# A change to a kernel

A Trainium2 kernel in raw Bass. Each change is traced through the code before it is run; then its result is given, and at the end why.

## The inputs

From the reference program:

~~~python
D_MODEL = 1024
BATCH = 1
SEQ = 1024
DEPTH = 1
MEM_LEN = 256
HEAD_DIM = 64
MIX_WIDTH = D_MODEL
DA_WIDTH = MIX_WIDTH // 2
SB_WIDTH = MIX_WIDTH - DA_WIDTH
DA_HEADS = DA_WIDTH // (2 * HEAD_DIM)
DA_V = 2 * HEAD_DIM
SB_HEADS = SB_WIDTH // HEAD_DIM
DA_Q_COLS = DA_HEADS * 2 * HEAD_DIM
DA_K_COLS = DA_HEADS * 2 * HEAD_DIM
DA_V_COLS = DA_HEADS * DA_V
SB_COLS = SB_HEADS * HEAD_DIM
IN_COLS = DA_Q_COLS + DA_K_COLS + DA_V_COLS + 3 * SB_COLS
ROT_DIM = HEAD_DIM // 4
ROPE_THETA = 500000.0
X_HEADS = 4
X_HEAD_DIM = D_MODEL // X_HEADS
D_FF = 4 * D_MODEL
Q_BLOCK = 128
EPS = 1e-6
MIX_WIDTH_2 = D_MODEL
ATTN_WIDTH = MIX_WIDTH_2 // 2
ATTN_Q_HEADS = ATTN_WIDTH // HEAD_DIM
ATTN_KV_HEADS = 2
KV_WIDTH = ATTN_KV_HEADS * HEAD_DIM
WINDOW = 128
ATTN_BLOCK = 128
RWKV_WIDTH = MIX_WIDTH_2 // 4
RWKV_HEADS = RWKV_WIDTH // HEAD_DIM
DECAY_LORA = 64
ICLR_LORA = 64
RWKV_LN_EPS = 64e-5
GLA_VAL_WIDTH = MIX_WIDTH_2 // 4
GLA_HEADS = 4
GLA_KEY_WIDTH = GLA_VAL_WIDTH // 2
def setup_inputs(seed=0):
    out = dict(first_inputs(seed))
    for name, value in second_inputs(seed + 1).items():
        if name != "x":
            out[name + "_2"] = value
    return out
def setup_inputs(seed=0):
    import zlib
    import numpy as np
    out = dict(_drawn_inputs(seed))
    spreads = {}
    factors = {'lambda_k1': 3.172,
     'lambda_q2': 3.367,
     'g_subln': 4.938,
     'g_cross': 8.0,
     'g_mem': 8.0,
     'g_mlp': 3.213,
     'norm_post_2': 4.094,
     'attn_sinks_2': 8.0,
     'rwkv_mu_w_2': 8.0,
     'rwkv_mu_a_2': 3.406,
     'rwkv_w2_2': 2.9,
     'rwkv_a0_2': 7.812,
     'rwkv_k_k_2': 11.116,
     'rwkv_k_a_2': 4.223,
     'rwkv_ln_w_2': 5.723,
     'rwkv_ln_b_2': 36.663,
     'gla_gk_b_2': 4.56,
     'gla_norm_w_2': 7.051}
    for name, (base, spread) in spreads.items():
        noise = np.random.default_rng([zlib.crc32(name.encode()), seed]).standard_normal(out[name].shape)
        drawn = base * np.exp(spread * noise) if base else spread * noise
        out[name] = __import__('jax').numpy.asarray(drawn.astype(out[name].dtype))
    for name, factor in factors.items():
        out[name] = (out[name] * factor).astype(out[name].dtype)
    return out
~~~

## The kernel

This version passes the check below. Parts that the changes do not touch are left out, as marked.

~~~python
import concourse.bass as bass
from concourse import mybir
from concourse.alu_op_type import AluOpType as ALU
from contextlib import ExitStack
import numpy as np
P = 128
D = 1024
T = 1024
KC = D // P
NT = T // P
HALF = 512
MEM = 256
# ... lines 13 to 15 left out
UNITS = 8
CREDIT = 2
PAD = 8
# ... lines 19 to 86 left out
def program(nc, xT_d, memT_d, pos_d, vec_d, const_d, bias_d, lora_d, w_d, out_d):
    F = mybir.dt.float32
    R = mybir.dt.float32r
# ... lines 90 to 93 left out
    with ctx:
# ... lines 95 to 102 left out
        def S(name):
            if name not in sems:
                sems[name] = ctx.enter_context(nc.semaphore(name))
            return sems[name]
        PS = ctx.enter_context(nc.psum_tensor("PS", [P, 8 * HALF], F))
        def bank(b, n=1):
            return PS[:, b * HALF:(b + n) * HALF]
        const = sb("const", [P, NCONST])
        vec = sb("vec", [P, NVEC])
        def cst(name):
            o, n = CONST[name]
            return const[:, o:o + n]
# ... lines 115 to 119 left out
        hT, uT, yT = h_all[:, :, PAD:PAD + T], u_all[:, :, :], y_all[:, :, :]
        NS = 4
        w_raw = sb("w_raw", [P, 2, D])
        w_hi, w_lo = sb("w_hi", [P, 2, D], R), sb("w_lo", [P, 2, D], R)
# ... lines 124 to 128 left out
        arena, arena_r = arena_t[:, :], arena_rt[:, :]
        def U(k, lo=0, hi=T):
            return uT[:, k, PAD + lo:PAD + hi]
        def pair(high, low):
            return lambda k, lo, hi: (high(k, lo, hi), low(k, lo, hi))
        def in_u(k, lo, hi):
            return u_r[:, k, PAD + lo:PAD + hi]
        def in_h(k, lo, hi):
            return h_r[:, k, PAD + lo:PAD + hi]
        def in_y(k, lo, hi):
            return y_r[:, k, lo:hi]
# ... lines 140 to 143 left out
        def high(e, out, x):
            return e.activation(out, x, ACT.Copy)
        def low(e, out, x, hi_part):
            return e.tensor_tensor(out, x, hi_part.bitcast(F), ALU.subtract)
# ... lines 148 to 150 left out
            def take(self, n):
                self.at += n
                assert self.at <= 17472, self.at
                return arena[:, self.at - n:self.at]
        def W(g, k):
            return w_hi[:, g % 2, k * P:(k + 1) * P], w_lo[:, g % 2, k * P:(k + 1) * P]
        w_in = [S("w_in0"), S("w_in1")]
        UNIT_MAIN = 3 * UNITS
# ... lines 159 to 168 stand in the diff
            if what == "next q":
                pool.wait_ge(S("proj_mm"), PROJ * u + 8)
                split_panel(pool, 3 * u + 3, 0, 3 * u + 3, 0)
            else:
# ... lines 173 to 181 stand in the diff
        NB = 6 * HALF
        NATURAL = [(k, h) for k in range(KC) for h in range(2)]
        FIRST_BY_HALF = [(0, 0), (1, 0), (0, 1), (1, 1)] + NATURAL[4:]
        LAST_BY_HALF = NATURAL[:-4] + [(6, 0), (7, 0), (6, 1), (7, 1)]
        NORM_SQUARES = {"mix": [(k, h) for h in range(2) for k in range(KC)], "mem": [(k, 0) for k in range(KC)], "x": NATURAL,
                        "mlp": LAST_BY_HALF, "fin": [(k + KC * x, h) for k, h in LAST_BY_HALF for x in range(2)], "post": LAST_BY_HALF}
        NORM_ADDS = {n: [] if n == "mix" else [(k, h) for k, h in NORM_SQUARES[n] if k % KC] for n in NORM_SQUARES}
        for _h in range(2):
            NORM_ADDS["fin"].insert(NORM_ADDS["fin"].index((2 * KC - 1, _h)) + 1, ("both", _h))
# ... lines 191 to 193 left out
        def norm_at(table, n, item):
            names = list(table)
            return sum(len(table[x]) for x in names[:names.index(n)]) + table[n].index(item) + 1
        def norm_cols(n, h):
            return slice(h * HALF, (h + 1) * HALF) if n != "mem" else slice(0, MEM)
        def norm_square(act, n, k, h, src, scale=1.0):
            act.activation(norm_sq[n](k)[:, norm_cols(n, h)], src, ACT.Square, scale=scale).then_inc(S("norm_sq_ready"), 1)
# ... lines 201 to 213 left out
        def norm_pe(pe, n, h):
            if n == "fin1":
                pe.wait_ge(S("norm_added"), norm_at(NORM_ADDS, "fin", ("both", h)))
                src, at = norm_sq["fin"](0), NB
            elif n == "fin":
                pe.wait_ge(S("norm_added"), norm_at(NORM_ADDS, n, ("both", h)))
                src, at = norm_sq["fin"](KC), 4 * HALF
            else:
                pe.wait_ge(S("norm_added"), norm_at(NORM_ADDS, n, (KC - 1, h)))
                src, at = norm_sq[n](0), NB
            c = norm_cols(n, h)
            pe.matmul(PS[:, at + c.start:at + c.stop], cst("ones"), src[:, c], start=True, stop=True).then_inc(S("norm_summed"), 1)
# ... lines 226 to 231 left out
        def norm_root(act, n, h, rs):
# ... lines 233 to 239 left out
            act.activation(rs[:, c], rs[:, c], ACT.Exp, scale=-0.5).then_inc(S("norm_rstd"), 1)
        def norm_ready(n, h):
            return S("norm_rstd"), norm_at(NORM_ROOTS, n, h)
# ... lines 243 to 245 left out
        def split_from(n):
            names = list(SPLIT_PIECES)
            return sum(SPLIT_PIECES[x] for x in names[:names.index(n)])
        def split_ready(n, pieces=None):
            return S("split_low"), split_from(n) + (SPLIT_PIECES[n] if pieces is None else pieces)
        def wait_split(pe, n, h):
            return lambda k: pe.wait_ge(*split_ready(n, KC * h + k + 1))
        def split_cols(n, h):
            return (0, MEM) if n == "mem" else (h * HALF, (h + 1) * HALF)
        def split_act(act, n, h, src, hi_place, ready, ks=range(KC), shift=None):
            lo, hi = split_cols(n, h)
            for k in ks:
                for sem, v in ready(k):
                    act.wait_ge(sem, v)
                if shift is None:
                    high(act, hi_place(k, lo, hi), src(k, lo, hi)).then_inc(S("split_high"), 1)
                else:
                    act.activation(hi_place(k, lo, hi), src(k, lo, hi), ACT.Identity, bias=shift(k)).then_inc(S("split_high"), 1)
        def split_dve(dve, n, h, src, hi_place, lo_place, norm=None, shift=None, ks=range(KC + 1)):
            lo, hi = split_cols(n, h)
            for k in ks:
                if norm is not None and k < KC:
                    source, gain, rs, name = norm
                    if k == 0:
                        dve.wait_ge(*norm_ready(name, h))
                    dve.scalar_tensor_tensor(src(k, lo, hi), source(k, lo, hi), gain(k), rs[:, lo:hi], ALU.mult, ALU.mult)\
                       .then_inc(S("norm_out"), 1)
                if k >= 1:
                    dve.wait_ge(S("split_high"), split_from(n) + KC * h + k)
                    hi_part = hi_place(k - 1, lo, hi)
                    if shift is None:
                        low(dve, lo_place(k - 1, lo, hi), src(k - 1, lo, hi), hi_part).then_inc(S("split_low"), 1)
                    else:
                        dve.scalar_tensor_tensor(lo_place(k - 1, lo, hi), src(k - 1, lo, hi), shift(k - 1), hi_part.bitcast(F),
                                                 ALU.add, ALU.subtract).then_inc(S("split_low"), 1)
        def in_(t):
            return lambda k, lo, hi: t[:, k, lo:hi]
        def chunk_product(pe, g, b, x, h, width=T, ready=None, order=range(KC), free=None):
            w = min(width, HALF)
            for k in order:
                if ready is not None:
                    ready(k)
                f, m = product(pe, b[:, :w], W(g, k), x(k, h * HALF, h * HALF + w), k == order[0], k == order[-1])
                if k == order[0] and (h == 0 if free is None else free):
                    f.then_inc(S("weight_free"), 1)
            return m
        def panel_product(pe, n, g, banks, evac_from, x, width, ready, order):
            for h in range(max(1, width // HALF)):
                pe.wait_ge(S(n + "_evac"), evac_from + h)
                chunk_product(pe, g, banks[h], x, h, width, ready=ready(h) if ready else None, order=order)\
                    .then_inc(S("gemm_mm"), 1)
        GEMM_FROM = {"wo": 0, "xk": 16, "xv": 24, "xq": 32, "xo": 48, "out2": 64}
        def frees(pieces, q):
# ... lines 299 to 310 stand in the diff
            p, h = pieces[q]
            piece_done(dve, n, q)
            dst = hT[:, p, h * HALF:(h + 1) * HALF]
            dve.tensor_tensor(dst, dst, bank(q % 4), ALU.add).then_inc(S(n + "_evac"), 1)
        def gemm_banks(j, halves):
            return [bank((halves * j + h) % 4) for h in range(halves)]
        def gemm_pe(pe, n, g0, count, x, ready, width=T, order=range(KC)):
            halves = max(1, width // HALF)
            with loop(pe, count // NS) as i:
                for j in range(NS):
                    panel_in(pe, NS * i + (g0 + j))
                    panel_product(pe, n, g0 + j, gemm_banks(j, halves), halves * (NS * i + j) + 1, x, width,
                                  ready if j == 0 else None, order)
        def gemm_evac(e, n, count, width, one, done=0):
            halves = max(1, width // HALF)
            with loop(e, count // NS) as i:
                for j in range(NS):
                    for h in range(halves):
                        e.wait_ge(S("gemm_mm"), halves * (NS * i + j + done) + (GEMM_FROM[n] + h + 1))
                        one(i, j, h, gemm_banks(j, halves)[h][:, :min(width, HALF)])
        ar = Arena()
        raw = ar.take(6 * HALF).rearrange("p (c t) -> p c t", c=6)
# ... lines 333 to 355 left out
        def proj_pe(pe, u, c):
# ... lines 357 to 360 left out
            if what == "ada":
                pe.wait_ge(w_in[1], 48 * u + 16 * (h + 1))
                for k in range(KC):
                    m = pe.matmul(b[:, 0:1], w_raw[:, 1, k * P:(k + 1) * P], cact[:, k:k + 1], start=(k == 0), stop=(k == KC - 1))
            else:
                if h == 0:
                    panel_in(pe, 3 * u + UNIT_PANEL[what])
                m = chunk_product(pe, UNIT_PANEL[what], b, u_mix, h, ready=wait_split(pe, "mix", h) if first else None,
                                  free=(h == 1) if first and what == "k" else None)
            m.then_inc(S("proj_mm"), 1)
        def proj_act(act, u, c):
            act.wait_ge(S("proj_mm"), PROJ * u + c + 1)
            what, h = (FIRST_CHUNKS if isinstance(u, int) else CHUNKS)[c]
            if what == "ada":
                act.activation(ada[:, bass.ds(3 * u + h, 1)] if not isinstance(u, int) else ada[:, 3 * u + h:3 * u + h + 1],
                               bank(c % 2)[:, 0:1], ACT.Copy).then_inc(S("proj_evac"), 1)
# ... lines 377 to 381 left out
        def turn_tiles(pe, b, src, n=4):
# ... lines 383 to 451 left out
        def da_act(act, i):
            act.preload_act_table_set("natural_log_exp_and_others")
            act.wait_ge(S("v_turned"), i + 1)
            act.activation(Vh[:, :, :].rearrange("p t f -> p (t f)"), bank(6, 2), ACT.Copy).then_inc(S("v_ready"), 1)
# ... lines 456 to 463 left out
            def copy_turned(t, rd):
                n = min(4, t + 1 - 4 * rd) * P
                act.wait_ge(S("tr_ready"), 12 * i + rounds(t) + rd + 1)
                act.activation(wgtT[:, 4 * P * rd:4 * P * rd + n], bank(6)[:, :n], ACT.Copy).then_inc(S("tr_copied"), 1)
            def take_o(h):
                act.wait_ge(S("av_ready"), 8 * i + 4 * h + 4)
                act.activation(oT[:, h * HALF:(h + 1) * HALF], bank(7), ACT.Copy).then_inc(S("o_evac"), 1)
# ... lines 471 to 490 left out
            act.activation(osq, bank(6, 2), ACT.Ln, bias=cst("eps"), scale=1.0 / P).then_inc(S("olog_ready"), 1)
            act.wait_ge(S("olog_ready"), i + 2)
            act.activation(osq, osq, ACT.Exp, scale=-0.5).then_inc(S("orstd_ready"), 1)
        def da_dve(dve, i):
            for x, dst in enumerate((qh, kh)):
                src = raw[:, 2 * x:2 * x + 2, :].rearrange("p c t -> p (c t)")
                dve.wait_ge(S("rot_ready"), 2 * i + x + 1)
                dve.tensor_tensor(dst, src, cosT, ALU.mult).then_inc(S("rope_part"), 1)
# ... lines 499 to 549 left out
        def sb_pe(pe, j, last):
# ... lines 551 to 555 left out
            for s in range(SB_N + 2):
# ... lines 557 to 567 left out
                if 1 <= s <= SB_N:
# ... lines 569 to 578 left out
                    if n in SB_CARRY:
                        if n > SB_CARRY[0]:
                            pe.wait_ge(S("sb_decay"), len(SB_CARRY) * j + SB_CARRY.index(n))
# ... lines 582 to 599 left out
        def sb_act(act, j, last):
            act.preload_act_table_set("natural_log_exp_and_others")
            act.wait_ge(S("proj_evac"), PROJ * (j + 4) + 9)
            for dst, c in ((qh, 0), (kh, 2)):
                act.activation(dst, raw[:, c:c + 2, :].rearrange("p c t -> p (c t)"), ACT.Copy).then_inc(S("sb_qkv"), 1)
            act.wait_ge(S("v_turned"), j + 5)
            act.activation(Vh[:, :, :].rearrange("p t f -> p (t f)"), bank(6, 2), ACT.Copy).then_inc(S("sb_qkv"), 1)
# ... lines 607 to 609 left out
            for s in range(SB_N + 1):
                if s < SB_N:
# ... lines 612 to 616 left out
                    act.activation(sb_cols(ab, s), sb_cols(ab, s), ACT.Exp, scale=-1.0).then_inc(S("sb_exp"), 1)
                    act.wait_ge(S("sb_exp"), SB_N * j + s + 1)
                    act.activation(sb_cols(ab, s), sb_cols(ab, s), ACT.Ln, bias=1.0).then_inc(S("sb_ln"), 1)
                if s >= 1:
# ... lines 621 to 626 left out
                    if n in SB_CARRY:
# ... lines 628 to 631 left out
                        act.activation(Eb[:, n % 2, :hi - lo], bank(7)[:, :hi - lo], ACT.Exp, scale=-1.0).then_inc(S("sb_decay"), 1)
# ... lines 633 to 635 left out
            act.activation(yT[:, bass.ds(j + 4, 1), :].rearrange("p o t -> p (o t)") if not isinstance(j, int) else yT[:, j + 4, :],
                           acc, ACT.Copy).then_inc(S("sb_y_ready"), 1)
        def sb_dve(dve, j):
            for s in range(SB_N + 2):
                if s < SB_N:
                    kb, lo, hi, diag = sb_item(s)
                    dve.wait_ge(S("sb_ln"), SB_N * j + s + 1)
                    if s >= 2:
                        n = s - 2
                        dve.wait_ge(S("sb_e"), SB_N * j + n + 1)
                        if n in SB_CARRY:
                            dve.wait_ge(S("sb_total"), len(SB_CARRY) * j + SB_CARRY.index(n) + 1)
                    soft = dve.scalar_tensor_tensor(sb_cols(sp, s), sb_z(s), 0.0, sb_cols(ab, s), ALU.max, ALU.add)
                    if diag:
                        soft.then_inc(S("sb_soft"), 1)
                        dve.wait_ge(S("sb_soft"), len(SB_DIAG) * j + SB_DIAG.index(s) + 1)
                        d = sp[:, s % 2, :, :P]
                        dve.tensor_tensor(d, d, cst("sb_strict").unsqueeze(1).broadcast_to([P, 2, P]), ALU.mult).then_inc(S("sb_sp"), 1)
# ... lines 654 to 668 left out
        def sb_pool(pool, j, last):
            pool.wait_ge(S("sb_qkv"), 3 * j + 1)
            pool.sem_inc(S("sb_acc_zero"), 1)
# ... lines 672 to 676 left out
        mraw = ar.take(KC * MEM).rearrange("p (k t) -> p k t", k=KC)
        mT = ar.take(KC * MEM).rearrange("p (k t) -> p k t", k=KC)
        mem_split_high, mem_split_low = (in_(arena_r[:, x * KC * MEM:(x + 1) * KC * MEM].rearrange("p (k t) -> p k t", k=KC))
                                         for x in range(2))
        mem_split = pair(mem_split_high, mem_split_low)
        m_rs, x_rs = ar.take(MEM), pos_f
        KcT = ar.take(KC * MEM).rearrange("p (k t) -> p k t", k=KC)
        Vc = ar.take(2 * D).rearrange("p (t f) -> p t f", t=2)
        VcT = arena[:, ar.at:ar.at + KC * MEM].rearrange("p (k t) -> p k t", k=KC)
        qcT = ar.take(KC * T).rearrange("p (k t) -> p k t", k=KC)
# ... lines 687 to 715 stand in the diff
                        for q in range(2):
                            m = pe.transpose(bank(2 + t % 2)[:, (2 * kt + q) * P:(2 * kt + q + 1) * P],
                                             Px[:, t % 2, q, kt * P:(kt + 1) * P], cst("ident"))
                    m.then_inc(S("x_turned"), 1)
# ... lines 720 to 743 stand in the diff
                        act.activation(Px[:, s % 2, q, :], bank(s % 2)[:, q * MEM:(q + 1) * MEM], ACT.Exp,
                                       bias=nm[:, 2 * s + q:2 * s + q + 1], accum_out=el[:, 2 * s + q:2 * s + q + 1])\
# ... lines 746 to 752 stand in the diff
                    dve.wait_ge(S("x_scores"), 4 * i + s + 1)
                    dve.reduce_max(nm[:, 2 * s:2 * s + 2], bank(s % 2).rearrange("p (q t) -> p q t", q=2), AX,
                                   negate=True).then_inc(S("x_nmax"), 1)
                if 1 <= s <= 4:
                    t = s - 1
                    dve.wait_ge(S("x_exp"), 8 * i + 2 * t + 2)
                    dve.reciprocal(er[:, 2 * t:2 * t + 2], el[:, 2 * t:2 * t + 2]).then_inc(S("x_recip"), 1)
                    dve.wait_ge(S("x_recip"), 4 * i + t + 1)
# ... lines 761 to 772 stand in the diff
        rl = [t[:, x * HALF:(x + 1) * HALF] for t in (ar.take(T), pos_f) for x in range(2)]
        ul_r = arena_r[:, 0:KC * T].rearrange("p (k t) -> p k t", k=KC)
        hid_r = arena_r[:, KC * T:2 * KC * T].rearrange("p (k t) -> p k t", k=KC)
        f_rs = arena[:, 2 * KC * T:2 * KC * T + T]
        norm_sq["mlp"] = norm_sq["post"] = lambda k: hid[:, k, :]
        norm_sq["fin"] = lambda k: ul[:, KC - 1 - k, :] if k < KC else U(k - KC)
        u_mlp = pair(in_u, lambda k, lo, hi: ul_r[:, k, lo:hi])
        x_hid = pair(in_y, lambda k, lo, hi: hid_r[:, k, lo:hi])
        DOWN_LAST = LAST_BY_HALF
        def down_pieces(g):
            return DOWN_LAST if isinstance(g, int) and g == 3 else NATURAL
        def mlp_pe(pe, g, after={}):
            pieces = FIRST_BY_HALF + [(KC + p, h) for p, h in down_pieces(g)]
            for q in range(32):
                p, h = pieces[q]
                if min(x for x in range(32) if pieces[x][0] == p) == q:
# ... lines 789 to 793 left out
                ready = None
                if isinstance(g, int) and g == 0 and p < 2:
                    ready = wait_split(pe, "mlp", h)
                if q in (16, 17):
                    ready = lambda k, h=h: pe.wait_ge(S("hid_split"), 16 * g + FIRST_BY_HALF.index((k, h)) + 1)
                chunk_product(pe, p, bank(q % 4), u_mlp if q < 16 else x_hid, h, ready=ready, free=frees(pieces, q)).then_inc(S("mlp_mm"), 1)
                for n, part in after.get(q, ()):
                    norm_pe(pe, n, part)
        def mlp_act(act, g):
            for q in range(17):
# ... lines 804 to 808 left out
                if q >= 1:
# ... lines 810 to 812 left out
                    high(act, y_r[:, c, cols], hid[:, c, cols]).then_inc(S("hid_high"), 1)
        def mlp_dve(dve, g):
            for q in range(17):
# ... lines 816 to 819 left out
                if q >= 1:
# ... lines 821 to 823 left out
                    low(dve, hid_r[:, c, cols], hid[:, c, cols], y_r[:, c, cols]).then_inc(S("hid_split"), 1)
# ... lines 825 to 834 left out
        def p2_pe(pe, q):
# ... lines 836 to 841 left out
            m = chunk_product(pe, G2 + p, bank(P2_BANK[q]), u_two, h, ready=wait_split(pe, "u2", h) if p < 2 else None,
                              free=frees(P2_PIECES, q))
# ... lines 844 to 859 left out
        def p2_act(act, q):
# ... lines 861 to 863 left out
            func, scale = ACT.Copy, 1.0
            if p < 4:
                dst, scale = aq[:, p, cols], 0.125
# ... lines 867 to 870 left out
            elif p == 6:
                dst, scale = gq[:, cols], 32 ** -0.5
# ... lines 873 to 886 left out
            act.activation(dst, b, func, scale=scale).then_inc(S("p2_evac"), 1)
# ... lines 888 to 899 left out
        def swa_pe(pe):
# ... lines 901 to 905 left out
            for s in range(18):
                if s < 16:
# ... lines 908 to 910 left out
                    for c in range(2):
                        for par in range(2):
                            r = slice(64 * par, 64 * par + 64)
                            src = ak if par == g else akx
# ... lines 915 to 930 left out
                if 1 <= s <= 16:
# ... lines 932 to 935 left out
                    else:
                        pe.wait_ge(S("v_copied"), 5)
# ... lines 938 to 942 left out
        def swa_act(act):
            act.wait_ge(S("v_turned"), V_WINDOW)
            act.activation(av.rearrange("p t f -> p (t f)"), bank(4, 2), ACT.Copy).then_inc(S("v_copied"), 1)
            for s in range(17):
# ... lines 947 to 957 left out
                if s >= 1:
# ... lines 959 to 961 left out
                    act.activation(pTw[:, lo // P:2, :, :].rearrange("p k h q -> p (k h q)"), bank(4 + lo // P, 2 - lo // P),
                                   ACT.Copy).then_inc(S("sw_tcopied"), 1)
# ... lines 964 to 1011 left out
        def gla_pe(pe, between):
# ... lines 1013 to 1029 left out
            for l in range(LEVELS):
# ... lines 1031 to 1045 left out
                if l == 0:
                    pe.wait_ge(S("v_copied"), 9)
# ... lines 1048 to 1076 left out
        def gla_act(act, between):
            act.dma_start(g_lora, lora_d[:, T:T + 256]).then_inc(S("glora_in"), 16)
            act.wait_ge(S("v_turned"), V_LINEAR)
            for x in range(2):
                for h in range(2):
                    act.activation(gv[:, 4 * h:4 * h + 4, x * P:(x + 1) * P], bank(4 + 2 * x + h).rearrange("p (t f) -> p t f", t=4),
                                   ACT.Copy).then_inc(S("v_copied"), 1)
            act.wait_ge(S("glora_in"), 16)
            high(act, gl_hi, g_lora).then_inc(S("small_high"), 1)
            act.wait_ge(S("gl_down"), 1)
            act.activation(gt, PS[0:16, 0:T], ACT.Copy).then_inc(S("gl_down_taken"), 1)
# ... lines 1088 to 1093 left out
            act.activation(gtmp, gtmp, ACT.Exp, scale=-1.0).then_inc(S("gl_soft"), 1)
            act.wait_ge(S("gl_soft"), 3)
            act.activation(gtmp, gtmp, ACT.Ln, bias=1.0).then_inc(S("gl_soft"), 1)
            for l in range(1, LEVELS + 1):
                if l < LEVELS:
                    act.wait_ge(S("gl_diff"), l)
                    act.activation(lv[:, l % 2, :], lv[:, l % 2, :], ACT.Exp, scale=1.0 / 16).then_inc(S("gl_exp"), 1)
# ... lines 1101 to 1103 left out
            act.activation(g_k, g_k, ACT.Exp, scale=1.0 / 16).then_inc(S("gl_end_exp"), 1)
            act.activation(g_q, gb, ACT.Exp, scale=1.0 / 16).then_inc(S("gl_end_exp"), 1)
            act.activation(elast.unsqueeze(2), last_of, ACT.Exp, scale=1.0 / 16).then_inc(S("gl_end_exp"), 1)
            act.wait_ge(S("gl_kt"), 1)
            act.activation(gkt, bank(4, 2).rearrange("p (c f) -> p c f", c=CH), ACT.Copy).then_inc(S("gl_kt_taken"), 1)
# ... lines 1109 to 1113 left out
            for hp in range(2):
# ... lines 1115 to 1117 left out
                act.activation(gsq[:, hp, :], bank(4, 2), ACT.Ln, bias=cst("eps5"), scale=1.0 / 64).then_inc(S("gl_log"), 1)
                act.wait_ge(S("gl_log"), hp + 1)
                act.activation(gsq[:, hp, :], gsq[:, hp, :], ACT.Exp, scale=-0.5).then_inc(S("gl_rstd"), 1)
        def gla_dve(dve, between):
            dve.memset(rkv[:, :, 0:PAD], 0.0).then_inc(S("rkv_pad"), 1)
            dve.wait_ge(S("small_high"), SMALL_GK)
            low(dve, gl_lo, g_lora, gl_hi).then_inc(S("small_low"), 1)
# ... lines 1125 to 1151 left out
            for l in range(LEVELS):
                if 1 <= l < LEVELS - 1:
                    diff(l + 1)
                for half in range(2):
# ... lines 1156 to 1158 left out
                    for h in range(4):
                        dst = gA[:, h, 4 * half:4 * half + 4, :]
                        src = bank(h).rearrange("p (c t) -> p c t", c=4)
                        if l == 0:
                            dve.tensor_tensor(dst, src, cst("ident").unsqueeze(1).broadcast_to([P, 4, P]), ALU.mult)\
                               .then_inc(S("gl_taken"), 1)
                        else:
                            o = CONST["level"][0] + (l - 1) * P
                            mask = const[:, o:o + P].bitcast(I32).unsqueeze(1).broadcast_to([P, 4, P])
                            dve.copy_predicated(dst, mask, src).then_inc(S("gl_taken"), 1)
# ... lines 1169 to 1229 left out
        class Pair:
# ... lines 1231 to 1244 left out
            def bank(self, b, n=1):
                return bank(4 * self.p + b, n)
            def two(self, b, part):
# ... lines 1248 to 1286 left out
        def rw_pre_act(act):
            for h in range(2):
                act.wait_ge(S("lora_mm"), h + 1)
                act.activation(lt[0:64, h * HALF:(h + 1) * HALF], bank(h)[0:64, :], ACT.Tanh).then_inc(S("lora_out"), 1)
                act.activation(lt[64:128, h * HALF:(h + 1) * HALF], bank(h)[64:128, :], ACT.Copy).then_inc(S("lora_out"), 1)
        def rw_pre_dve(dve):
# ... lines 1293 to 1298 left out
            for x in range(6):
                if x >= 2:
                    dve.wait_ge(S("rkv_mixed"), x - 1)
                dve.tensor_tensor(mixd[x % 2], rkv[:, x, PAD - 1:PAD + T - 1], rkv[:, x, PAD:], ALU.subtract).then_inc(S("rkv_diff"), 1)
# ... lines 1303 to 1648 left out
        def y3_act(act, n):
# ... lines 1650 to 1652 left out
            high(act, in_h(k, lo, hi), yT[:, k, lo:hi]).then_inc(S("split_high"), 1)
        def y3_dve(dve, n):
            k, lo, hi = Y3[n]
            dve.wait_ge(S("split_high"), split_from("y3") + n + 1)
            low(dve, in_y(k, lo, hi), yT[:, k, lo:hi], in_h(k, lo, hi)).then_inc(S("split_low"), 1)
        def y3_ready(pe, h):
            return lambda k: pe.wait_ge(*split_ready("y3", max(n for n in range(len(Y3)) if Y3[n][0] == k and Y3[n][1] <= h * HALF) + 1))
# ... lines 1660 to 1666 left out
        def _(sync):
# ... lines 1668 to 1670 left out
            def load_panel(g, x):
                sync.dma_start(w_raw[:, x, :], w_d[bass.ds(g, 1), :, :].rearrange("o p n -> p (o n)")).then_inc(w_in[x], 16)
            with loop(sync, UNITS) as u:
                for s in range(3):
                    sync.wait_ge(S("w_split"), 3 * u + (s + CREDIT))
# ... lines 1676 to 1678 left out
            sync.wait_ge(S("w_split"), UNIT_MAIN + CREDIT)
# ... lines 1680 to 1682 left out
            with loop(sync, LATER // 2 - 1) as i:
                for x in range(2):
                    sync.wait_ge(S("w_split"), 2 * i + (UNIT_MAIN + CREDIT + x + 1))
# ... lines 1686 to 1692 left out
        def _(dve):
# ... lines 1694 to 1710 left out
            dve.tensor_scalar(ang, posf, cst("inv_freq"), None, ALU.mult).then_inc(S("ang_step"), 1)
# ... lines 1712 to 1734 left out
            dve.sem_inc(S("wo_evac"), 4)
            for h in range(2):
                split_dve(dve, "y1", h, in_(yT), in_u, in_y)
# ... lines 1738 to 1741 left out
            def add_wo(q):
                piece_add(dve, "wo", NATURAL, q)
                if q >= 3:
                    norm_add(dve, "x", *NATURAL[q - 1])
            for q in range(8):
                add_wo(q)
            split_dve(dve, "mem", 0, in_(mT), mem_split_high, mem_split_low, (in_(mraw), lambda k: vcol("g_mem", k), m_rs, "mem"))
            for q in range(8, 16):
                add_wo(q)
            dve.wait_ge(S("wo_evac"), 20)
            dve.sem_inc(S("xk_evac"), 4)
# ... lines 1753 to 1764 stand in the diff
                    dve.wait_ge(S("xo_evac"), q + 5)
                    dve.sem_inc(S("dn_evac"), 1)
            def sum_mlp(q):
                if LAST_BY_HALF[q][0] > 0:
                    norm_add(dve, "mlp", *LAST_BY_HALF[q])
            mlp_norm = (in_(hT), lambda k: vcol("g_mlp", k), f_rs, "mlp")
# ... lines 1771 to 1776 left out
            split_dve(dve, "mlp", 0, in_(ul), in_u, in_(ul_r), mlp_norm, ks=range(3))
            sum_mlp(14)
            add_xo(15)
            split_dve(dve, "mlp", 0, in_(ul), in_u, in_(ul_r), mlp_norm, ks=range(3, 4))
# ... lines 1781 to 1848 left out
            def final(h, ks):
                c = slice(h * HALF, (h + 1) * HALF)
                for k in ks:
                    if k == 0:
                        dve.wait_ge(*norm_ready("post", h))
# ... lines 1854 to 1868 left out
        def _(pool):
            pool.sem_inc(S("w_split"), CREDIT)
            pool.wait_ge(S("const_in"), 16)
            split_panel(pool, 0, 0, 0, 0)
            with loop(pool, 5) as u:
                for what in ("k", "v", "next q"):
                    split_unit_panel(pool, u, what)
            with loop(pool, 3) as j:
# ... lines 1877 to 1885 stand in the diff
            split_later_panel(pool, (LATER - 8) // 2, 1)
            with loop(pool, 3) as i:
                for x in range(2):
                    split_later_panel(pool, i + (LATER - 8) // 2 + 1, x)
        @block.scalar
        def _(act):
# ... lines 1892 to 1915 left out
            act.sem_inc(S("proj_evac"), 1)
            act.sem_inc(S("olog_ready"), 1)
# ... lines 1918 to 1925 left out
            act.activation(cosT, posf, ACT.Sin, bias=cst("half_pi"), scale=-1.0).then_inc(S("ang_ready"), 1)
# ... lines 1927 to 1937 left out
            for h in range(2):
                split_act(act, "y1", h, in_(yT), in_u, lambda k: [(S("da_y_ready"), k + 1) if k < 4 else (S("sb_y_ready"), k - 3)])
# ... lines 1940 to 1942 left out
            def x_square(q):
                k, h = NATURAL[q]
                act.wait_ge(S("wo_evac"), q + 5)
                norm_square(act, "x", k, h, hT[:, k, h * HALF:(h + 1) * HALF])
            for q in range(8):
                x_square(q)
            norm_root(act, "mem", 0, m_rs)
# ... lines 1950 to 1983 stand in the diff
                norm_square(act, "mlp", k, h, hT[:, k, h * HALF:(h + 1) * HALF])
            def mlp_split(h, ks):
                split_act(act, "mlp", h, in_(ul), in_u, lambda k: [norm_out("mlp", k, h)], ks)
            for q in range(15):
                mlp_square(q)
# ... lines 1989 to 1995 left out
            with loop(act, 2) as g:
                mlp_act(act, g + 1)
            mlp_act(act, 3)
            def fin_square(q):
                k, h = LAST_BY_HALF[q]
                src = hT[:, k, h * HALF:(h + 1) * HALF]
# ... lines 2002 to 2007 left out
                else:
                    c = slice(h * HALF, (h + 1) * HALF)
                    act.dma_start(park_d[:, k, c], src).then_inc(S("parked" if h == 0 else "park_late"), 16)
# ... lines 2011 to 2025 left out
            for q in range(12):
                p2_act(act, q)
                if q == 3:
                    for h in range(2):
                        norm_root(act, "fin1", h, pos_f)
                    act.wait_ge(*norm_ready("fin1", 1))
# ... lines 2032 to 2051 left out
            act.dma_start(uT[:, :, PAD:], park_d[:, 0:KC, :]).then_inc(S("parked"), 16)
            act.dma_start(pos_f, park_d[:, KC, :]).then_inc(S("parked"), 16)
            act.sem_inc(S("out2_evac"), 4)
            for q in range(16):
# ... lines 2056 to 2058 left out
                act.activation(Z[:, k, h * HALF:(h + 1) * HALF], bank(q % 4), ACT.Copy).then_inc(S("out2_evac"), 1)
# ... lines 2060 to 2063 left out
        def _(pe):
            pe.sem_inc(S("weight_free"), CREDIT)
            pe.wait_ge(S("const_in"), 16)
            pe.wait_ge(S("lam_prod"), 2)
            pe.matmul(bank(0)[:, 0:2], cst("ones"), lamt[:, 0:2], start=True, stop=True).then_inc(S("lam_sum"), 1)
# ... lines 2069 to 2073 left out
            with loop(pe, 4) as i:
                da_pe(pe, i)
            with loop(pe, 3) as j:
                sb_pe(pe, j, False)
            sb_pe(pe, 3, True)
            for q in range(16):
                piece_pe(pe, "wo", UNIT_MAIN, NATURAL, q, pair(in_u, in_y), ready=wait_split(pe, "y1", q) if q < 2 else None)
                if q == 7:
                    norm_pe(pe, "mem", 0)
            gemm_pe(pe, "xk", UNIT_MAIN + 8, 8, mem_split, lambda h: wait_split(pe, "mem", h), width=MEM)
# ... lines 2084 to 2101 stand in the diff
            with loop(pe, 2) as g:
                mlp_pe(pe, g + 1)
            mlp_pe(pe, 3, {30: [("fin", 0)]})
            for q in range(12):
                p2_pe(pe, q)
                if q == 0:
# ... lines 2108 to 2132 left out
def lay_out(inputs):
# ... lines 2134 to 2148 left out
    order = [4 * x + 2 * c + par for x in range(2) for par in range(2) for c in range(2)]
# ... lines 2150 to 2198 left out
~~~

## The check

Each version is built for the chip and then run in the instruction-level simulator with its race detector on. The run must end, and the outputs must be finite and agree with the reference within bounds. A version can fail by a data race, a semaphore race, a deadlock, NaN or inf, wrong values, a read of memory that it has not written, or a refusal by the build. The simulator fills memory that was never written with NaN and refuses most reads of bytes that still belong to an earlier tile.

## Change 1, to the kernel above

~~~diff
--- before.py
+++ after.py
@@ -159,10 +159,13 @@
         LATER = w_d.shape[0] - 2 * UNIT_MAIN
         def panel_in(pe, m):
             pe.wait_ge(S("w_split"), m + (1 + CREDIT))
-        def split_panel(pool, m, raw, came, place):
-            pool.wait_ge(w_in[raw], 16 * came + 16)
-            pool.tensor_tensor(w_hi[:, place, :], w_raw[:, raw, :], cst("ones")[:, 0:1].broadcast_to([P, D]), ALU.mult)\
-                .then_inc(S("w_high"), 1)
+        def panel_high(e, raw, came, place):
+            e.wait_ge(w_in[raw], 16 * came + 16)
+            return w_hi[:, place, :], w_raw[:, raw, :]
+        def split_panel(pool, m, raw, came, place, taken=False):
+            if not taken:
+                out, src = panel_high(pool, raw, came, place)
+                pool.tensor_tensor(out, src, cst("ones")[:, 0:1].broadcast_to([P, D]), ALU.mult).then_inc(S("w_high"), 1)
             pool.wait_ge(S("w_high"), m + 1)
             low(pool, w_lo[:, place, :], w_raw[:, raw, :], w_hi[:, place, :]).then_inc(S("w_split"), 1)
         def split_unit_panel(pool, u, what):
@@ -173,9 +176,13 @@
                 s = 1 if what == "k" else 2
                 pool.wait_ge(S("weight_free"), 3 * u + (s + CREDIT))
                 split_panel(pool, 3 * u + s, 0, 3 * u + s, s % 2)
-        def split_later_panel(pool, two, x):
+        def split_later_panel(pool, two, x, taken=False):
             pool.wait_ge(S("weight_free"), 2 * two + (UNIT_MAIN + x + CREDIT))
-            split_panel(pool, 2 * two + (UNIT_MAIN + x), x, two + UNIT_MAIN, x)
+            split_panel(pool, 2 * two + (UNIT_MAIN + x), x, two + UNIT_MAIN, x, taken)
+        def take_panel(act, n):
+            act.wait_ge(S("weight_free"), UNIT_MAIN + n + CREDIT)
+            out, src = panel_high(act, n % 2, n // 2 + UNIT_MAIN, n % 2)
+            high(act, out, src).then_inc(S("w_high"), 1)
         SMALL_GK, SMALL_WA = 1, 3
         def loop(e, n):
             return e.Fori(0, n)
@@ -299,12 +306,13 @@
             p = pieces[q][0]
             before = max([x for x in range(len(pieces)) if pieces[x][0] == p - 1], default=-1)
             return q == min(x for x in range(before + 1, len(pieces)) if pieces[x][0] == p)
-        def piece_pe(pe, n, g0, pieces, q, x, ready=None, order=range(KC)):
+        def piece_pe(pe, n, g0, pieces, q, x, ready=None, order=range(KC), banks=(0, 1, 2, 3)):
             p, h = pieces[q]
             if min(y for y in range(16) if pieces[y][0] == p) == q:
                 panel_in(pe, g0 + p)
             pe.wait_ge(S(n + "_evac"), q + 1)
-            chunk_product(pe, g0 + p, bank(q % 4), x, h, ready=ready, order=order, free=frees(pieces, q)).then_inc(S("gemm_mm"), 1)
+            chunk_product(pe, g0 + p, bank(banks[q % len(banks)]), x, h, ready=ready, order=order, free=frees(pieces, q))\
+                .then_inc(S("gemm_mm"), 1)
         def piece_done(e, n, q):
             e.wait_ge(S("gemm_mm"), GEMM_FROM[n] + q + 1)
         def piece_add(dve, n, pieces, q):
@@ -687,29 +695,57 @@
         norm_sq["x"] = lambda k: qcT[:, k, :]
         norm_sq["mem"] = lambda k: KcT[:, k, :]
         ar2 = Arena()
-        kx = ar2.take(2 * MEM).rearrange("p (c t) -> p c t", c=2)
-        vx = ar2.take(2 * MEM).rearrange("p (t f) -> p t f", t=2)
         Px = ar2.take(4 * MEM).rearrange("p (b q t) -> p b q t", b=2, q=2)
         pT = ar2.take(2 * T).rearrange("p (t q) -> p t q", t=2)
         assert ar2.at <= 2 * KC * MEM
-        qx = uT[:, 0:2, PAD:PAD + T]
         def dyn(t, k, n, lo=0, hi=None):
             return t[:, bass.ds(k, n), lo:hi]
+        XQ_BANKS = (6, 7)
+        XQ_AT = UNIT_MAIN + 24
+        def xq_pe(pe, q):
+            piece_pe(pe, "xq", XQ_AT, NATURAL, q, pair(in_u, in_y), ready=wait_split(pe, "x", q) if q < 2 else None, banks=XQ_BANKS)
+        def xq_act(act, q):
+            p, h = NATURAL[q]
+            piece_done(act, "xq", q)
+            act.activation(qcT[:, p, h * HALF:(h + 1) * HALF], bank(XQ_BANKS[q % 2]), ACT.Copy, scale=1.0 / 16).then_inc(S("xq_evac"), 1)
+        def x_fill(i, s):
+            return 4 * i + 4 + s if i < 3 and s < 4 else None
+        Y2 = [(k, h) for h in range(2) for k in range(6)] + [(6, 0), (7, 0), (6, 1), (7, 1)]
+        def y2_fill(i, s):
+            return range(3 * s, 3 * s + 3) if i == 3 and s < 4 else ()
+        def y2_act(act, n):
+            k, h = Y2[n]
+            if n == 0:
+                piece_done(act, "xq", 15)
+            act.wait_ge(S("x_o_evac"), 4 * (k // 2) + 2 * h + k % 2 + 1)
+            high(act, in_u(k, h * HALF, (h + 1) * HALF), qcT[:, k, h * HALF:(h + 1) * HALF]).then_inc(S("split_high"), 1)
+        def y2_dve(dve, n):
+            k, h = Y2[n]
+            dve.wait_ge(S("split_high"), split_from("y2") + n + 1)
+            low(dve, in_y(k, h * HALF, (h + 1) * HALF), qcT[:, k, h * HALF:(h + 1) * HALF], in_u(k, h * HALF, (h + 1) * HALF))\
+                .then_inc(S("split_low"), 1)
+        def y2_ready(pe, h):
+            return lambda k: pe.wait_ge(*split_ready("y2", max(Y2.index((j, h)) for j in range(k + 1)) + 1))
         def x_pe(pe, i):
-            pe.wait_ge(S("x_copied"), 3 * i + 3)
+            pe.wait_ge(S("xq_evac"), 4 * i + 4 + len(XQ_BANKS))
+            if i == 0:
+                pe.wait_ge(S("xv_evac"), 12)
+                pe.wait_ge(S("v_copied"), 4)
             for s in range(6):
                 if s < 4:
-                    if s >= 2:
+                    if 4 * i + s >= 2:
                         pe.wait_ge(S("x_exp"), 8 * i + 2 * s - 2)
                     for q in range(2):
                         lo = (2 * s + q) * P
                         for c in range(2):
-                            m = pe.matmul(bank(s % 2)[:, q * MEM:(q + 1) * MEM], qx[:, c, lo:lo + P], kx[:, c, :],
+                            m = pe.matmul(bank(s % 2)[:, q * MEM:(q + 1) * MEM], qcT[:, 2 * i + c, lo:lo + P], KcT[:, 2 * i + c, :],
                                           start=(c == 0), stop=(c == 1))
                     m.then_inc(S("x_scores"), 1)
+                if x_fill(i, s) is not None:
+                    xq_pe(pe, x_fill(i, s))
                 if 1 <= s <= 4:
                     t = s - 1
-                    if t >= 2:
+                    if 4 * i + t >= 2:
                         pe.wait_ge(S("x_tcopied"), 4 * i + t - 1)
                     pe.wait_ge(S("x_probs"), 8 * i + 2 * t + 2)
                     for kt in range(2):
@@ -720,24 +756,23 @@
                 if s in (3, 5):
                     h = s // 4
                     pe.wait_ge(S("x_tcopied"), 4 * i + 2 * h + 2)
-                    if h == 1:
-                        pe.wait_ge(S("x_o_evac"), 4 * i + 2)
+                    if 2 * i + h >= 1:
+                        pe.wait_ge(S("x_o_evac"), 4 * i + 2 * h)
                     for dc in range(2):
                         for kt in range(2):
-                            m = pe.matmul(bank(4 + dc), vx[:, kt, dc * P:(dc + 1) * P], pT[:, kt, h * HALF:(h + 1) * HALF],
-                                          start=(kt == 0), stop=(kt == 1))
+                            c = i * MEM + dc * P
+                            m = pe.matmul(bank(4 + dc), Vc[:, kt, c:c + P], pT[:, kt, h * HALF:(h + 1) * HALF], start=(kt == 0), stop=(kt == 1))
                         m.then_inc(S("x_o_mm"), 1)
         def x_act(act, i):
-            act.activation(qx, dyn(qcT, 2 * i, 2), ACT.Copy).then_inc(S("x_copied"), 1)
-            act.activation(kx, dyn(KcT, 2 * i, 2), ACT.Copy).then_inc(S("x_copied"), 1)
-            act.activation(vx, Vc[:, :, bass.ds(i * MEM, MEM)], ACT.Copy).then_inc(S("x_copied"), 1)
             def turned(t):
                 act.wait_ge(S("x_turned"), 4 * i + t + 1)
+                if i >= 1:
+                    act.wait_ge(S("x_o_mm"), 4 * i - 2 + t // 2 * 2)
                 act.activation(pT[:, :, t * MEM:(t + 1) * MEM], bank(2 + t % 2).rearrange("p (k q) -> p k q", k=2),
                                ACT.Copy).then_inc(S("x_tcopied"), 1)
             for s in range(5):
                 if s < 4:
-                    if s >= 2:
+                    if 4 * i + s >= 2:
                         act.wait_ge(S("x_turned"), 4 * i + s - 1)
                     act.wait_ge(S("x_nmax"), 4 * i + s + 1)
                     for q in range(2):
@@ -746,7 +781,10 @@
                            .then_inc(S("x_exp"), 1)
                 if s >= 1:
                     turned(s - 1)
-            act.wait_ge(S("x_o_mm"), 4 * i + 4)
+                if x_fill(i, s) is not None:
+                    xq_act(act, x_fill(i, s))
+                for n in y2_fill(i, s):
+                    y2_act(act, n)
         def x_dve(dve, i):
             for s in range(6):
                 if s < 4:
@@ -761,12 +799,13 @@
                     for q in range(2):
                         dve.tensor_scalar(Px[:, t % 2, q, :], Px[:, t % 2, q, :], er[:, 2 * t + q:2 * t + q + 1], None,
                                           ALU.mult).then_inc(S("x_probs"), 1)
+                for n in y2_fill(i, s):
+                    y2_dve(dve, n)
                 if s in (3, 5):
                     h = s // 4
                     for dc in range(2):
                         dve.wait_ge(S("x_o_mm"), 4 * i + 2 * h + dc + 1)
-                        dve.tensor_copy(yT[:, bass.ds(2 * i + dc, 1), h * HALF:(h + 1) * HALF].rearrange("p o t -> p (o t)"),
-                                        bank(4 + dc)).then_inc(S("x_o_evac"), 1)
+                        dve.tensor_copy(qcT[:, 2 * i + dc, h * HALF:(h + 1) * HALF], bank(4 + dc)).then_inc(S("x_o_evac"), 1)
         ar = Arena()
         ul = ar.take(KC * T).rearrange("p (k t) -> p k t", k=KC)
         hid = ar.take(KC * T).rearrange("p (k t) -> p k t", k=KC)
@@ -1753,12 +1792,12 @@
             norm_add(dve, "x", *NATURAL[15])
             for h in range(2):
                 split_dve(dve, "x", h, in_(yT), in_u, in_y, (in_(hT), lambda k: vcol("g_cross", k), x_rs, "x"))
-            with loop(dve, 4) as i:
+            for i in range(4):
                 x_dve(dve, i)
             dve.wait_ge(S("x_o_evac"), 16)
             dve.sem_inc(S("xo_evac"), 4)
-            for h in range(2):
-                split_dve(dve, "y2", h, in_(yT), in_u, in_y)
+            for n in range(12, 16):
+                y2_dve(dve, n)
             def add_xo(q):
                 piece_add(dve, "xo", LAST_BY_HALF, q)
                 if q >= 12:
@@ -1877,9 +1916,15 @@
                 sb_pool(pool, j, False)
             sb_pool(pool, 3, True)
             split_later_panel(pool, 0, 1)
-            with loop(pool, (LATER - 8) // 2 - 1) as i:
+            with loop(pool, 3) as i:
                 for x in range(2):
                     split_later_panel(pool, i + 1, x)
+            with loop(pool, 8) as i:
+                for x in range(2):
+                    split_later_panel(pool, i + 4, x, True)
+            with loop(pool, (LATER - 8) // 2 - 12) as i:
+                for x in range(2):
+                    split_later_panel(pool, i + 12, x)
             split_later_panel(pool, (LATER - 8) // 2, 0)
             for hf in range(2):
                 rw_pool(pool, hf)
@@ -1950,34 +1995,39 @@
             split_act(act, "mem", 0, in_(mT), mem_split_high, lambda k: [norm_out("mem", k, 0)])
             for q in range(8, 16):
                 x_square(q)
+                if q in (13, 15):
+                    take_panel(act, 8 + (q - 13) // 2)
             def x_split(h, ks):
                 split_act(act, "x", h, in_(yT), in_u, lambda k: [norm_out("x", k, h)], ks)
-            def take_k(i, j, h, b):
-                act.activation(dyn(KcT, NS * i + j, 1).rearrange("p o t -> p (o t)"), b, ACT.Copy).then_inc(S("xk_evac"), 1)
-            def take_v(i, j, h, b):
-                act.activation(dyn(VcT, NS * i + j, 1).rearrange("p o t -> p (o t)"), b, ACT.Copy).then_inc(S("xv_evac"), 1)
-            def take_q(i, j, h, b):
-                act.activation(dyn(qcT, NS * i + j, 1, h * HALF, (h + 1) * HALF).rearrange("p o t -> p (o t)"), b,
-                               ACT.Copy, scale=1.0 / 16).then_inc(S("xq_evac"), 1)
-            gemm_evac(act, "xk", 8, MEM, take_k)
+            for j in range(8):
+                act.wait_ge(S("gemm_mm"), GEMM_FROM["xk"] + j + 1)
+                act.activation(KcT[:, j, :], bank(j % 4)[:, :MEM], ACT.Copy).then_inc(S("xk_evac"), 1)
+                if j < 7:
+                    take_panel(act, 10 + j)
             act.wait_ge(S("xk_evac"), 12)
             act.sem_inc(S("xv_evac"), 4)
             for h in range(2):
                 norm_root(act, "x", h, x_rs)
+                if h == 0:
+                    take_panel(act, 17)
+            act.wait_ge(*norm_ready("x", 1))
+            act.sem_inc(S("xq_evac"), len(XQ_BANKS))
             for j in range(8):
+                act.wait_ge(S("gemm_mm"), GEMM_FROM["xv"] + j + 1)
+                act.activation(VcT[:, j, :], bank(j % 4)[:, :MEM], ACT.Copy).then_inc(S("xv_evac"), 1)
+                if j < 6:
+                    take_panel(act, 18 + j)
                 x_split(j // 4, range(2 * (j % 4), 2 * (j % 4) + 2))
-                act.wait_ge(S("gemm_mm"), GEMM_FROM["xv"] + j + 1)
-                take_v(j // NS, j % NS, 0, gemm_banks(j, 1)[0][:, :MEM])
             act.wait_ge(S("v_turned"), V_MEM)
+            xq_act(act, 0)
             for b in range(4):
-                act.activation(Vc[:, b // 2, b % 2 * HALF:(b % 2 + 1) * HALF], bank(4 + b), ACT.Copy).then_inc(S("v_copied"), 1)
-            act.sem_inc(S("xq_evac"), 4)
-            gemm_evac(act, "xq", 8, T, take_q)
-            act.wait_ge(S("xq_evac"), 20)
-            with loop(act, 4) as i:
+                act.activation(Vc[:, b // 2, b % 2 * HALF:(b % 2 + 1) * HALF], bank(2 + b), ACT.Copy).then_inc(S("v_copied"), 1)
+            for q in range(1, 4):
+                xq_act(act, q)
+            for i in range(4):
                 x_act(act, i)
-            for h in range(2):
-                split_act(act, "y2", h, in_(yT), in_u, lambda k: [(S("x_o_evac"), 4 * (k // 2) + 3 + k % 2)])
+            for n in range(12, 16):
+                y2_act(act, n)
             def mlp_square(q):
                 k, h = LAST_BY_HALF[q]
                 act.wait_ge(S("xo_evac"), q + 5)
@@ -2084,18 +2134,20 @@
             for h in range(2):
                 norm_pe(pe, "x", h)
             gemm_pe(pe, "xv", UNIT_MAIN + 16, 8, mem_split, lambda h: wait_split(pe, "mem", h), width=MEM)
+            for q in range(2):
+                xq_pe(pe, q)
             pe.wait_ge(S("xv_evac"), 12)
-            pe.wait_ge(*norm_ready("x", 1))
             for t in range(2):
                 for b in range(2):
                     for x in range(4):
-                        m = pe.transpose(bank(4 + 2 * t + b)[:, x * P:(x + 1) * P], VcT[:, 4 * b + x, t * P:(t + 1) * P], cst("ident"))
+                        m = pe.transpose(bank(2 + 2 * t + b)[:, x * P:(x + 1) * P], VcT[:, 4 * b + x, t * P:(t + 1) * P], cst("ident"))
             m.then_inc(S("v_turned"), 1)
-            gemm_pe(pe, "xq", UNIT_MAIN + 24, 8, pair(in_u, in_y), lambda h: wait_split(pe, "x", h))
-            with loop(pe, 4) as i:
+            for q in range(2, 4):
+                xq_pe(pe, q)
+            for i in range(4):
                 x_pe(pe, i)
             for q in range(16):
-                piece_pe(pe, "xo", UNIT_MAIN + 32, LAST_BY_HALF, q, pair(in_u, in_y), ready=wait_split(pe, "y2", q) if q < 2 else None)
+                piece_pe(pe, "xo", UNIT_MAIN + 32, LAST_BY_HALF, q, pair(in_u, in_y), ready=y2_ready(pe, q) if q < 2 else None)
                 if q == 14:
                     norm_pe(pe, "mlp", 0)
             mlp_pe(pe, 0, {0: [("mlp", 1)]})
~~~

### Trace

1. Hunks in order.
 - `panel_high` is factored out of `split_panel`, and a `taken` flag skips Pool's high part.
 - `take_panel` lets ScalarE write `w_hi` and increment `w_high`.
 - `piece_pe` gains `banks`.
 - The copies `kx`, `vx`, `qx` go. `Px` and `pT` now start at arena column 0.
 - Other new functions are `xq_pe`, `xq_act`, `x_fill`, `y2_fill`, `y2_act`, `y2_dve` and `y2_ready`, with the list `Y2`.
 - `x_pe`, `x_act` and `x_dve` become unrolled, with waits across heads. Head output goes into `qcT` instead of `yT`.
 - Pool's later loop is cut into 3, 8 (taken) and the rest.
 - ScalarE's main sequence is reordered. The V transposes move from banks 4-7 to 2-5.

2. Which panels does each engine take? Pool's taken loop is `i + 4` for 8 trips, so n = 8..23. ScalarE takes 8 and 9 at q = 13 and 15, 10..16 in xk, 17 between the norm roots, and 18..23 in xv. Both cover 16 panels in the same order. Pool's others in the loop that was cut are two = 1..3 (n = 2..7) and two = 12 up to `(LATER-8)//2 - 1`, so nothing is skipped or repeated. `n % 2`, `n // 2 + UNIT_MAIN` and the place match the old x, came and place.

3. Can `w_high` be met by the wrong increment, now that two engines raise it? `take_panel(8)` waits `weight_free >= 24 + 8 + 2`. With the 2 credits this means 32 frees, so panel 7's first matmul is done. That matmul stood behind `panel_in`, hence behind Pool's `w_split` for panel 7, which stood behind Pool's own high. ScalarE's increment therefore follows all of Pool's earlier ones. For n = 24, Pool first waits `w_high` for panel 23, so the hand-back is ordered too. `w_raw` is reloaded only after `w_split`, which follows ScalarE's read through `w_high`. The place `n % 2` is free, because panel n-1 starting on in-order TensorE means panel n-2 has finished.

4. Does ScalarE block itself in these waits?
 - n = 8 needs wo piece 14, which needs `wo_evac` 15 (piece 10 added). The squares needed for that are already issued.
 - n = 9 needs the first xk matmul. DVE reaches `sem_inc(xk_evac, 4)` with squares up to 15, all issued earlier. The mem split lies between `add_wo(7)` and `add_wo(8)`.
 - n = 10 + j needs panel 9 + j, taken one step before.
 - n = 17 needs xv panel 16. TensorE passes `norm_pe` x for both halves, `xv_evac` already has its 4, and panel 16 was taken at j = 6.
 - n = 23 at j = 5 needs panel 22, taken at j = 4.
 - Panel 24 is Pool's, released when panel 23 starts. No cycle appears.

5. Banks 6 and 7 held the x norm sums. xq's two credits come after `act.wait_ge(*norm_ready("x", 1))`, so the Ln reads are finished before xq(0). xq(q) waits `xq_evac >= q+1`; with 2 initial, piece q-2 has been taken, which fits two banks.

6. `VcT` aliases `qcT[:, 0:2, :]`, since it begins at `ar.at` before `qcT` is taken. Does `xq_act(0)` destroy V before the transposes? It stands after `wait_ge(S("v_turned"), V_MEM)`. TensorE issues xq 0 and 1 into banks 6 and 7, then the transposes, then xq 2, which waits for piece 0's evacuation. The transposes never depend on that evacuation, so there is no deadlock. They wait `xv_evac` 12 = 4 + 8, freeing banks 2 and 3 and completing VcT. `Vc` reads `bank(2 + b)` with the same b order as before.

7. Head start. `x_pe(0)` waits `xq_evac` 6 (pieces 0..3, chunks 0 and 1) and `v_copied` 4, so banks 2-5 are free and Vc is written. `x_pe(1)` waits 10, which is pieces 0..7; `x_pe(3)` waits 18, which is all 16. Fill pieces are 4..7, 8..11 and 12..15. At (i=0, s=2) xq 6 needs piece 4, evacuated by ScalarE at s=0. The fill at s=1 needs piece 3, evacuated before the heads start.

8. Cross-head reuse.
 - Scores (1, 0): `x_exp >= 6` covers items 0..2, and the bank's last user is item 2.
 - Transposes (1, 0): `x_tcopied >= 3`, item 2 copied.
 - Px (1, 0): `x_turned >= 3`, item 2 turned.
 - pT (1, t=0): `x_o_mm >= 2`, head 0's first half read. At t=2 it is 4, the second half.
 - Banks 4 and 5 (i, h): `x_o_evac >= 4i + 2h`, exactly the preceding groups.
 - `nm` and `el`: the slot's former reader is four items back, covered by the two-item waits.

9. `Px` and `pT` take 1024 + 2048 = 3072 columns, within the asserted 4096, and overlie mem_split. Their first ScalarE write follows its wait for xv's last product. KcT and Vc lie above. The fp32 matmul operands stay fp32 and within one bank.

10. Output into `qcT`. DVE overwrites `qcT[:, 2i+dc, half h]` after `x_o_mm`. Columns of half 0 are read by scores s = 0, 1, which TensorE issues before that product; half 1 likewise by s = 2, 3. xq fills write later chunks. `yT` must stay intact because `in_y` holds x's low part until xq 15; that is respected.

11. y2. `y2_act(0)` waits xq 15 before overwriting `in_u`, and DVE's write into `in_y` follows through `split_high`. n = 0..11 needs `x_o_evac` at most 12, all from heads 0..2. n = 12..15 needs 13..16. DVE's y2 for step s follows its own reduce_max and probs, while ScalarE's follows `turned(s-1)`, which needs just those probs. No cycle. `y2_ready`: for h=0, k=6 the index is 12, k=7 is 13; for h=1, k = 0..5 are 6..11, then 14 and 15. xo's first two pieces are (0,0) and (0,1), so q serves as h.

12. A new lifetime: `qcT` (8448..16640) overlaps `hid` (8192..16384), where mlp squares go. Could `mlp_square(0)` overwrite values y2 still reads? It waits `xo_evac` 5, raised by `add_xo(0)`, which DVE runs after `y2_dve(15)`. VectorE is strict FIFO, so its reads have ended, and ScalarE's own reads ended before them: each `y2_act` raises `split_high`, and `y2_dve(15)` waits for all 16.

13. Engine legality: ScalarE writing fp32r from fp32 by Copy is the form `high` already uses in SBUF. Pool touches only SBUF. The low part subtracts whatever high was stored, so the sum is unaffected. Lines inside `norm_root` and the size of `SPLIT_PIECES["y2"]` are left out; the printed old code split 16 y2 pieces, matching the 16 new ones.

14. Weighing: the riskiest accesses are `w_high` raised by two engines, closed by `act.wait_ge(S("weight_free"), UNIT_MAIN + n + CREDIT)`, and `xq_act(0)` over VcT, closed by the `v_turned` wait. No fault was found, so a pass is the forecast.

Verdict before the run: it passes the check (chance of passing: 88 in 100).

### Result

The version passed the check. It also gave the right result on a Trainium2 chip.

## Why change 1 passed

A near version failed with a data race:

~~~text
RaceCondition: Single-core race (core 0)
READ(arena) without proper synchronization with prior op WRITE(arena) which is Activation instruction #611, but this READ is only synchronized with Activation instructions through #610.
Prior Instruction I-3899 : ACT Activation wait:S[gemm_mm]>=33 out=[dt.float32@arena_set+8448:[[17472, 128], [1, 512]]] in=[dt.float32@PS_set+3072:[[4096, 128], [1, 512]], 0, 0.0625, 0] func=ActivationFunctionType.Copy  update:S[xq_evac]++1
[cut]
~~~

From that version to this one:

~~~diff
--- before.py
+++ after.py
@@ -2019,6 +2019,6 @@
                     take_panel(act, 18 + j)
                 x_split(j // 4, range(2 * (j % 4), 2 * (j % 4) + 2))
+            act.wait_ge(S("v_turned"), V_MEM)
             xq_act(act, 0)
-            act.wait_ge(S("v_turned"), V_MEM)
             for b in range(4):
                 act.activation(Vc[:, b // 2, b % 2 * HALF:(b % 2 + 1) * HALF], bank(2 + b), ACT.Copy).then_inc(S("v_copied"), 1)
~~~

`VcT` starts at the arena column where `qcT` is taken next, so `qcT` chunk 0, half 0 covers `VcT` chunks 0 and 1. TensorE now issues xq pieces 0 and 1 before it transposes `VcT`. A finished xq piece 0 therefore says nothing about the V transposes. What holds back ScalarE's first write into `qcT` is `act.wait_ge(S("v_turned"), V_MEM)` placed before `xq_act(act, 0)`: `v_turned` is raised by the last transpose, and matmuls complete in program order.

The near version has these two lines swapped. Its message names the early write: `wait:S[gemm_mm]>=33` is `GEMM_FROM["xq"]` 32 plus 1, `PS_set+3072` is bank 6, the scale 0.0625 is `1.0 / 16`, and `arena_set+8448` is the start of `qcT`. The reader is cut from the message; it is likely a transpose of `VcT`. TensorE's `xv_evac` wait orders it after the copies into `VcT`, but not against Activation #611. The deciding rule comes from code and message: two engines on the same bytes, at least one of them writing, need a semaphore path in one direction. On a chip the swapped order could turn q values into V; not run.

The trace in hindsight. The forecast was right. Step 6 decided it: it found that `VcT` aliases `qcT[:, 0:2, :]` and closed the risk with the `v_turned` wait, the line whose move makes the near version fail. Step 14 ranked that access among the two riskiest. Recounted: 24 + 8 + 2 = 34 with 2 credits gives 32 frees; x_pe(0) waits 6, x_pe(1) waits 10, x_pe(3) waits 18; `Px` and `pT` take 3072 of 4096 columns; `qcT` spans 8448 to 16640. Step 13 rested partly on left-out lines, `norm_root` and the y2 count in `SPLIT_PIECES`. The pass settles that doubt for the simulator, and the chip run gave the right result.

To carry over. When products are moved ahead of transposes on TensorE, and their evacuation writes a buffer that aliases the transposes' source, check that the evacuating engine waits for the last transpose before its first write, since waiting for its own product does not cover it.
